# A change to a kernel

A Trainium2 kernel in raw Bass for eight cores. Each change is traced through the code before it is run; then its result is given, and at the end why.

## The inputs

From the reference program:

~~~python
D_MODEL = 1024
BATCH = 4
SEQ = 4096
DEPTH = 1
DEC_BATCH = 16
DEC_SEQ = 16
PAST_LEN = 4096
CHUNK = 64
D_MIX = D_MODEL
D_POOL = D_MIX // 2
D_CONV = D_MIX - D_POOL
POOL_WINDOWS = (2, 4, 8, 16)
N_POOL_GROUPS = len(POOL_WINDOWS)
POOL_GROUP = D_POOL // N_POOL_GROUPS
POOL_HIST = max(POOL_WINDOWS) - 1
CONV_WIDTH = 31
CONV_HIST = CONV_WIDTH - 1
D_IN = 2 * D_POOL + 3 * D_CONV
RMS_EPS = 1e-6
LN_EPS = 1e-5
kernel_name = "hymba_pool_conformer_stream"
def setup_inputs(seed: int = 0) -> dict:
    key = jax.random.key(seed)
    ks = jax.random.split(key, 16)
    f32 = jnp.float32
    nrm = lambda k, s: jax.random.normal(k, s, f32)
    return {
        'x_prompt': nrm(ks[0], (BATCH, SEQ, D_MODEL)),
        'x_sample': nrm(ks[1], (DEC_BATCH, DEC_SEQ, D_MODEL)),
        'cache_pool': nrm(ks[2], (DEPTH, DEC_BATCH, POOL_HIST, D_POOL)),
        'cache_conv': 0.5 * nrm(ks[3], (DEPTH, DEC_BATCH, CONV_HIST, D_CONV)),
        'norm_g': 1.0 + 0.05 * nrm(ks[4], (DEPTH, D_MODEL)),
        'w_in': nrm(ks[5], (DEPTH, D_MODEL, D_IN)) * D_MODEL ** -0.5,
        'pool_mix': nrm(ks[6], (DEPTH, N_POOL_GROUPS, POOL_GROUP, POOL_GROUP)) * POOL_GROUP ** -0.5,
        'pool_scale': 1.0 + 0.1 * nrm(ks[7], (DEPTH, D_POOL)),
        'dw_w': nrm(ks[8], (DEPTH, CONV_WIDTH, D_CONV)) * CONV_WIDTH ** -0.5,
        'dw_b': 0.02 * nrm(ks[9], (DEPTH, D_CONV)),
        'ln_g': 1.0 + 0.05 * nrm(ks[10], (DEPTH, D_CONV)),
        'ln_b': 0.02 * nrm(ks[11], (DEPTH, D_CONV)),
        'pw_w': nrm(ks[12], (DEPTH, D_CONV, D_CONV)) * D_CONV ** -0.5,
        'pw_b': 0.02 * nrm(ks[13], (DEPTH, D_CONV)),
        'w_out': nrm(ks[14], (DEPTH, D_MIX, D_MODEL)) * D_MIX ** -0.5,
        'final_g': 1.0 + 0.05 * nrm(ks[15], (D_MODEL,)),
    }
~~~

## The kernel

This version passes the check below. Parts that the changes do not touch are left out, as marked.

~~~python
import functools
from contextlib import ExitStack
import numpy as np
import concourse.bass as bass
import concourse.mybir as mybir
from concourse.bass_utils import run_bass_kernel_spmd
F32 = mybir.dt.float32
BF16 = mybir.dt.bfloat16
ALU = mybir.AluOpType
AF = mybir.ActivationFunctionType
class Sched:
    def __init__(self, nc):
        self.nc = nc
        self.ops = []
        self.last_w = {}
        self.readers = {}
        self.last_dma = {}
        self.cur_batch = {}
        self.batch_last = {}
        self.over = []
    def op(self, eng, fn, reads=(), writes=(), dma=None, batch=None):
        idx = len(self.ops)
        deps = set()
        for k in reads:
            if k in self.last_w:
                deps.add(self.last_w[k])
        for k in writes:
            if k in self.last_w:
                deps.add(self.last_w[k])
            deps.update(self.readers.get(k, ()))
            if k not in self.last_w:
                for new, olds in self.over:
                    if k.startswith(new):
                        for old in olds:
                            if old in self.last_w:
                                deps.add(self.last_w[old])
                            deps.update(self.readers.get(old, ()))
        same_batch = (batch is not None and self.cur_batch.get(dma) == batch)
        if dma is not None and dma in self.last_dma and not same_batch:
            deps.add(self.last_dma[dma])
        deps.discard(idx)
        self.ops.append(dict(eng=eng, fn=fn, deps=deps, dma=dma, batch=batch))
        if batch is not None:
            self.cur_batch[dma] = batch
            self.batch_last[(dma, batch)] = idx
        if dma is not None:
            self.last_dma[dma] = idx
        for k in writes:
            self.last_w[k] = idx
            self.readers[k] = set()
        for k in reads:
            self.readers.setdefault(k, set()).add(idx)
        return idx
    def emit(self, stack):
# ... lines 55 to 98 left out
        for st in cnt:
            nm = ('d_' + st[1]) if isinstance(st, tuple) else ('e_' + st)
            sems[st] = stack.enter_context(nc.semaphore(nm))
        nwait = 0
        for i, o in enumerate(ops):
# ... lines 104 to 115 left out
            if isinstance(st, tuple):
                ins.then_inc(sems[st], 16)
            elif i in signal:
                ins.then_inc(sems[st], 1)
        return dict(n_ops=len(ops), n_waits=nwait, n_signal=len(signal))
NPH = 16
NQ = 4
TAU = 128
VT = 130
UT = 129
WINS = (2, 4, 8, 16)
NTAP = 31
NG = 64
GCH = 8
NCHUNK = 8
EPS_RMS = 1e-6
EPS_LN = 1e-5
NPP = 153
NHG = 4
NXA = 8
def build_program():
    nc = bass.Bass("TRN2", target_bir_lowering=False)
    def din(name, shape):
        return nc.dram_tensor(name, list(shape), F32, kind="ExternalInput").ap()
    def dout(name, shape):
        return nc.dram_tensor(name, list(shape), F32, kind="ExternalOutput").ap()
# ... lines 142 to 152 left out
    wt_d = din("wtab", (128, NCHUNK, 384))
    pp_d = din("pp", (128, NPP))
    id_d = din("ident", (128, 128))
    yp_d = dout("yp", (2048, 1024))
    ys_d = dout("ys", (32, 1024))
    st_d = dout("states", (128, 540))
    vd_d = nc.dram_tensor("vdram", [NQ, 512, 4 * VT], BF16, kind="Internal").ap()
    base = (nc.sbuf_base + 63) // 64 * 64
    top = nc.sbuf_usable_end
    with ExitStack() as st:
        def at(off, name, shape, dt):
            n = 1
            for s_ in shape[1:]:
                n *= s_
            n *= 2 if dt == BF16 else 4
            off = (off + 31) // 32 * 32
            assert base + off + n <= top, (name, base + off + n, top)
            return nc.alloc_sbuf_tensor_at(name, list(shape), dt, offset=base + off), off + n
        o = 0
        HT, o = at(o, "HT", (128, NQ, 8, 512), BF16)
        z_win = o
        WIN, o = at(o, "WIN", (128, 20, 1024), BF16)
        WOUT, z = at(z_win, "WOUT", (128, 8, 1024), BF16)
# ... lines 176 to 180 left out
        STG = {}
# ... lines 182 to 187 left out
        MIXC = [None, None]
        MIXC[0], z = at(z_vs, "MIXC0", (128, 4, 512), BF16)
        MIXC[1], z = at(z, "MIXC1", (128, 4, 512), BF16)
        assert z <= o
        z_u = o
        U, o = at(o, "U", (128, 4, NPH, UT), F32)
        CO, z = at(z_u, "CO", (128, NPH, 512), F32)
        assert z <= o
        z_a = o
        XA = []
        for k in range(4):
            t, o = at(o, "XA%d" % k, (128, 1024), F32)
            XA.append(t)
        HG = []
        for k in range(NHG):
            t, o = at(o, "HG%d" % k, (128, 1024), BF16)
            HG.append(t)
        THH, o = at(o, "THH", (128, 4, 64), F32)
        SGPH, o = at(o, "SGPH", (128, 4, 32), F32)
        PRODS, o = at(o, "PRODS", (128, 2, 16, NTAP), F32)
        PSA, o = at(o, "PSA", (128, 2, 32), F32)
        ONE, o = at(o, "ONE", (1, 128), F32)
        PSB, o = at(o, "PSB", (128, 2, 32), F32)
        PL, z = at(z_a, "PL", (128, 4, NPH, TAU), BF16)
        z_p = z
        PA, z = at(z, "PA", (128, NPH, UT), F32)
        PB, z = at(z, "PB", (128, NPH, UT), F32)
        o = max(o, z)
        SGC = [None, None]
        SGC[0], z = at(z_p, "SGC0", (128, 4, 512), F32)
        SGC[1], z = at(z, "SGC1", (128, 4, 512), F32)
        assert z <= o
        z_v = o
        VST = [None, None]
        VST[0], o = at(o, "VST0", (128, 4, 4, VT), BF16)
        VST[1], o = at(o, "VST1", (128, 4, 4, VT), BF16)
        TH = [None, None]
        TH[0], o = at(o, "TH0", (128, 512), F32)
        TH[1], o = at(o, "TH1", (128, 512), F32)
        SGP = [None] * 4
        SGP[2], z = at(z_v, "SGP2", (128, 512), F32)
        SGP[3], z = at(z, "SGP3", (128, 512), F32)
        SGP[0], z = at(o - 4096, "SGP0", (128, 512), F32)
        SGP[1], z = at(z, "SGP1", (128, 512), F32)
        assert z <= o
        LNOT, z = at(z_v, "LNOT", (128, 4, 512), BF16)
        LNZH, z = at(z, "LNZH", (32, 512), F32)
        ST, z = at(z, "ST", (128, 540), F32)
        assert z <= o - 4096
        assert z <= o
        z_w = o
        WT = [None] * 4
        for k in range(3):
            WT[k], o = at(o, "WT%d" % k, (128, 24, 128), BF16)
        z = z_w
        for k in range(4, NXA):
            t, z = at(z, "XA%d" % k, (128, 1024), F32)
            XA.append(t)
        XR = [None] * 4
        z = z_w
        for k in range(4):
            XR[k], z = at(z, "XR%d" % k, (128, 1024), F32)
        assert z <= o
        GB, z = at(o, "GB", (128, 1024), F32)
        WT[3], o = at(o, "WT3", (128, 24, 128), BF16)
        WTAB = [None, None]
        WTAB[0], o = at(o, "WTAB0", (128, 24, 16), F32)
        WTAB[1], o = at(o, "WTAB1", (128, 24, 16), F32)
        FGB, z = at(z_win + 24576, "FGB", (128, 1024), F32)
        ID32, o = at(o, "ID32", (128, 128), F32)
        IDB, o = at(o, "IDB", (128, 128), BF16)
        PP, o = at(o, "PP", (128, NPP), F32)
        o = (o + 31) // 32 * 32
        NEGH, o = at(o, "NEGH", (128, 4), F32)
        STAT, o = at(o, "STAT", (128, 72), F32)
        BNS, o = at(o, "BNS", (128, 17, 6), F32)
        MV, o = at(o, "MV", (128, 17, 2), F32)
# ... lines 265 to 273 left out
        XH, o = at(o, "XH", (64, 1024), F32)
        HTH, o = at(o, "HTH", (128, 8, 64), BF16)
        US, o = at(o, "US", (128, 4, 2, 32), F32)
        VS32, o = at(o, "VS32", (128, 4, 2, 48), F32)
        PLS, o = at(o, "PLS", (128, 4, 32), BF16)
        PMW, o = at(o, "PMW", (128, 4, 128), BF16)
        z = 2048
        SGCH, o = at(o, "SGCH", (128, 4, 32), F32)
        COS, o = at(o, "COS", (128, 4, 32), F32)
        MIXPH, o = at(o, "MIXPH", (128, 4, 32), BF16)
        MIXCH, z = at(z, "MIXCH", (128, 4, 32), BF16)
        LNOTH, z = at(z, "LNOTH", (128, 4, 32), BF16)
        o_end = o
        PSB_ = [st.enter_context(nc.psum_tensor("PS%d" % s, [128, 512], F32)) for s in range(8)]
        PSH = [p.bitcast(BF16)[:] for p in PSB_]
        S = Sched(nc)
        k_win = ['WIN%d' % m for m in range(12)]
        k_u = ['U%dq%d' % (c, q) for c in range(4) for q in range(4)] + ['U%dh' % c for c in range(4)]
        k_a = ['XA%d' % k for k in range(NXA)] + ['HG%d' % k for k in range(NHG)] + ['PSA', 'PSB', 'PRS', 'ONE'] + \
            ['THH%d' % c for c in range(4)] + ['SGPH%d' % c for c in range(4)]
        k_v = ['VST%dc%d' % (s, c) for s in range(2) for c in range(4)] + ['VST0h', 'VST1h', 'TH0', 'TH1']
        k_w = ['WT%d_%d' % (s, j) for s in range(4) for j in range(8)]
        k_v0 = ['VST0c%d' % c for c in range(4)] + ['VST0h']
        k_v1 = ['VST1c%d' % c for c in range(4)] + ['VST1h']
        k_h0 = ['HT%d' % p for p in range(4)]
        for p in range(8, 16):
            S.over.append(('HT%d' % p, ['STG%d' % m for m in (8, 9, 10, 11)]))
        for m in (12, 16):
            S.over.append(('WIN%d' % m, ['STG%d' % i for i in (0, 4, 1, 5)]))
        for q in range(4):
            S.over.append(('VS%d' % q, ['STG%d' % i for i in (2, 6, 3, 7)]))
        for new, olds in (
                ('WOUT', k_win), ('PWW', k_win), ('DWB', k_win),
                ('MIXC', ['VS%d' % q for q in range(4)]), ('CO', k_u),
                ('PL', k_a), ('PA', k_a), ('PB', k_a), ('SGC', ['PA', 'PB']),
                ('SGP0', ['TH0']), ('SGP1', ['TH1']), ('SGP2', k_v0), ('SGP3', k_v0),
                ('LNOT', k_v0 + ['SGP2', 'SGP3']), ('LNZH', k_v0 + k_v1), ('XR', k_w),
                ('WT0_', ['XA%d' % k for k in range(4, NXA)]), ('WT1_', ['XA%d' % k for k in range(4, NXA)]),
                ('WT2_', ['XA%d' % k for k in range(4, NXA)]), ('WT3_', ['GB']), ('STO', k_v1),
                ('FGB', ['WIN12']),
                ('JUNKB', k_h0),
                ('MIXCH', k_h0), ('THLNO', k_h0), ('T16', [])):
            S.over.append((new, olds))
        held = set()
        cnt = dict(ps=0, hg=0, th=0, sgp=0, lt=0)
        def psum():
            while cnt['ps'] % 8 in held:
                cnt['ps'] += 1
            i = cnt['ps'] % 8
            cnt['ps'] += 1
            return i, 'PS%d' % i
        def r3(ap, a):
            return ap.rearrange("p (a b) -> p a b", a=a)
        def load(dst, src, key, chan, eng='sp', extra=()):
            S.op(eng, lambda e: e.dma_start(out=dst, in_=src), writes=[key] + list(extra), dma=chan)
        def act(out, in_, func, reads, writes, **kw):
            S.op('act', lambda e: e.activation(out=out, in_=in_, func=func, **kw), reads=reads, writes=writes)
        def tt(out, a, b, op, reads, writes, eng='dve'):
            S.op(eng, lambda e: e.tensor_tensor(out=out, in0=a, in1=b, op=op), reads=reads, writes=writes)
        def ts(out, a, s1, op0, reads, writes, s2=None, op1=None, eng='dve'):
            if op1 is None:
                S.op(eng, lambda e: e.tensor_scalar(out=out, in0=a, scalar1=s1, scalar2=None, op0=op0),
                     reads=reads, writes=writes)
            else:
                S.op(eng, lambda e: e.tensor_scalar(out=out, in0=a, scalar1=s1, scalar2=s2, op0=op0, op1=op1),
                     reads=reads, writes=writes)
        def stt(out, a, s, b, op0, op1, reads, writes):
            S.op('dve', lambda e: e.scalar_tensor_tensor(out=out, in0=a, scalar=s, in1=b, op0=op0, op1=op1),
                 reads=reads, writes=writes)
        def mm(out, lhsT, rhs, start, stop, reads, writes):
            S.op('pe', lambda e: e.matmul(out, lhsT=lhsT, rhs=rhs, start=start, stop=stop),
                 reads=reads, writes=writes)
        def tr(out, in_, ident, reads, writes):
            S.op('pe', lambda e: e.transpose(out=out, in_=in_, identity=ident), reads=reads, writes=writes)
        MU, MVB, MVA, MGP, MGC = 8, 0, 4, 12, 16
        wkey = {}
        def load_win(lo, hi, chan):
            for m in range(lo, hi):
                wkey[m] = 'WIN%d' % lo
            S.op('pool', lambda e: e.dma_start(out=WIN[:, lo:hi, :],
                                               in_=win_d[:, lo:hi].rearrange("p m k c -> p m (k c)")),
                 writes=['WIN%d' % lo], dma=chan)
        def stage_win(m, eng):
            load(STG[m][:], win_d[:, m].rearrange("p k c -> p (k c)"), 'STG%d' % m, 'w%d' % m, eng)
        def cast_win(m, eng):
            wkey[m] = 'WIN%d' % m
            S.op(eng, lambda e: e.tensor_copy(out=WIN[:, m, :], in_=STG[m][:]), reads=['STG%d' % m],
                 writes=['WIN%d' % m])
        def wk(m, k):
            return WIN[:, m, k * 128:(k + 1) * 128]
        xt_d = xp_d.rearrange("(t p) d -> p t d", p=NPH)
        def load_x(p, eng='sp'):
            s = p % NXA
            load(XA[s][:], xt_d[p], 'XA%d' % s, 'xa%d' % s, eng)
# ... lines 368 to 375 left out
        def stat(i, kind):
            c = i * 4 + kind
            return STAT[:, c:c + 1], 'ST%d' % c
        def rms(i, xt, xk, a, npart, junk, junkk):
            ss, ssk = stat(i, a)
            rs, rsk = stat(i, a + 1)
            S.op('act', lambda e: e.activation(out=junk, in_=xt, func=AF.Square, scale=1.0 / 32.0,
                                               accum_out=ss[0:npart, :]),
                 reads=[xk, 'STAT'], writes=[ssk, junkk])
            ts(ss[0:npart, :], ss[0:npart, :], EPS_RMS, ALU.add, [ssk], [ssk])
            tt(rs[0:npart, :], ss[0:npart, :], NEGH[0:npart, 0:1], ALU.pow, [ssk, 'NEGH', 'STAT'], [rsk], eng='pool')
            return rs, rsk
        def pre(p):
            n = 64 if p == 'h' else 128
            i = 16 if p == 'h' else p
            xt = XH[0:64, :] if p == 'h' else XA[p % NXA][:]
            xk = 'XH' if p == 'h' else 'XA%d' % (p % NXA)
            h = cnt['hg'] % NHG
            cnt['hg'] += 1
            rs, rsk = rms(i, xt, xk, 0, n, HG[h][0:n, :], 'HG%d' % h)
            hg_of[p] = h
            stt(HG[h][0:n, :], xt, rs[0:n, :], GB[0:n, :], ALU.mult, ALU.mult, [xk, rsk, 'GB'], ['HG%d' % h])
        def trans(p):
            n = 64 if p == 'h' else 128
            h = hg_of[p]
            b, bk = psum()
            for k in range(8):
                tr(PSH[b][:, k * n:(k + 1) * n], HG[h][0:n, k * 128:(k + 1) * 128], IDB[0:n, 0:n],
                   ['HG%d' % h, 'IDB'], [bk])
            if p == 'h':
                act(HTH[:], r3(PSH[b][:, 0:512], 8), AF.Copy, [bk], ['HTH'])
            else:
                q, pq = p // 4, p % 4
                act(HT[:, q, :, pq * 128:(pq + 1) * 128], r3(PSH[b], 8), AF.Copy, [bk], ['HT%d' % p])
        def proj(q, m):
# ... lines 411 to 419 left out
            return PSB_[b], bk
        def u_unit(q, c):
            acc, bk = proj(q, MU + c)
            if q == 'h':
                act(US[:, c, :, 16:32], r3(acc[:, 0:32], 2), AF.Copy, [bk], ['USn%d' % c])
                act(U[:, c, :, 0:1], acc[:, 32:64].rearrange("p (a b) -> p a b", b=2)[:, :, 1:2], AF.Copy,
                    [bk], ['U%dh' % c])
            else:
                act(U[:, c, 4 * q:4 * q + 4, 1:UT], r3(acc[:], 4), AF.Copy, [bk], ['U%dq%d' % (c, q)])
        def u_tiles(q):
            bs = [psum() for _ in range(4)]
            held.update(b for b, _ in bs)
            def tile(j, cs=(0, 1, 2, 3)):
                for c in cs:
                    for k in range(8):
                        mm(PSB_[bs[c][0]][:, j * 128:(j + 1) * 128], wk(MU + c, k),
                           HT[:, q, k, j * 128:(j + 1) * 128], k == 0, k == 7, [wkey[MU + c], 'HT%d' % (4 * q + j)],
                           [bs[c][1]])
            def out():
                for c in range(4):
                    act(U[:, c, 4 * q:4 * q + 4, 1:UT], r3(PSB_[bs[c][0]][:], 4), AF.Copy, [bs[c][1]],
                        ['U%dq%d' % (c, q)])
                    held.discard(bs[c][0])
            return tile, out
        def v_unit(q, c):
            acc, bk = proj(q, MVB + c)
            if q == 'h':
                act(THH[:, c, :], acc[:, 0:64], AF.Tanh, [bk], ['THH%d' % c], scale=0.5)
                acc2, bk2 = proj(q, MVA + c)
                stt(VS32[:, c, :, 32:48], r3(THH[:, c, 0:32], 2), 1.0, r3(acc2[:, 0:32], 2), ALU.add, ALU.mult,
                    [bk2, 'THH%d' % c], ['VSn%d' % c])
                stt(VH[:, c, :, :], THH[:, c, 32:64].rearrange("p (a b) -> p a b", b=2), 1.0,
                    acc2[:, 32:64].rearrange("p (a b) -> p a b", b=2), ALU.add, ALU.mult,
                    [bk2, 'THH%d' % c], ['VH%d' % c])
                return
            t = cnt['th'] % 2
            cnt['th'] += 1
            act(TH[t][:], acc[:], AF.Tanh, [bk], ['TH%d' % t], scale=0.5)
            acc2, bk2 = proj(q, MVA + c)
            s = q % 2
            th3, ac3 = r3(TH[t][:], 4), r3(acc2[:], 4)
            stt(VST[s][:, c, :, 2:VT], th3, 1.0, ac3, ALU.add, ALU.mult, [bk2, 'TH%d' % t], ['VST%dc%d' % (s, c)])
            v32 = V32T[:, c, :].rearrange("p (t a) -> p a t", t=2)[:, 4 * q:4 * q + 4, :]
            stt(v32, th3[:, :, 126:128], 1.0, ac3[:, :, 126:128], ALU.add, ALU.mult,
                [bk2, 'TH%d' % t], ['V32T%d_%d' % (q, c)])
        def v_halo(q):
            s = q % 2
            S.op('pool', lambda e: e.tensor_copy(out=VST[s][:, :, :, 0:2], in_=VH[:, :, 4 * q:4 * q + 4, :]),
                 reads=['VH%d' % c for c in range(4)], writes=['VST%dh' % s])
        def v_shuffle(q):
            s = q % 2
            S.op('sp', lambda e: e.dma_start(
                out=vd_d[q].rearrange("(c p) x -> p c x", p=128), in_=VST[s][:].rearrange("p c a x -> p c (a x)")),
                reads=['VST%dc%d' % (s, c) for c in range(4)] + ['VST%dh' % s], writes=['VD%d' % q], dma='vw%d' % s)
            S.op('sp', lambda e: e.dma_start(
                out=VS[32 * q:32 * q + 32, :, :],
                in_=vd_d[q].rearrange("(g j) (a x) -> (j a) g x", j=8, a=4)),
                reads=['VD%d' % q], writes=['VS%d' % q], dma='vr%d' % s)
        def add(out, a, b, rd, wr):
            tt(out, a, b, ALU.add, rd, wr)
        def pool_init():
            for t, k in ((PA, 'PA'), (PB, 'PB')):
                S.op('dve', lambda e, t=t: e.memset(t[:, :, 0:1], 0.0), writes=[k])
        def pool_group(c):
            uk = ['U%dq%d' % (c, q) for q in range(4)] + ['U%dh' % c]
            u3 = U[:, c]
            bufs = [(PA[:], 'PA'), (PB[:], 'PB')]
            items = []
            src, sk = u3, uk
            k = 1
            def level(dst, dk, src, sk, k):
                add(dst[:, k:16, :], src[:, k:16, :], src[:, 0:16 - k, :], sk, [dk])
                add(dst[:, 0:k, 1:UT], src[:, 0:k, 1:UT], src[:, 16 - k:16, 0:TAU], sk, [dk])
            def last(src, sk):
                stt(PL[:, c, :, :], src[:, :, 1:UT], 1.0 / WINS[c], u3[:, :, 1:UT], ALU.mult, ALU.subtract,
                    sk + uk, ['PL%d' % c])
                tt(T16[:], src[:, :, 1:2].rearrange("p a b -> p (a b)"), INV[:, c, :], ALU.mult,
                   sk + ['INV%d' % c], ['T16'])
                tt(PL[:, c, :, 0:1].rearrange("p a b -> p (a b)"), T16[:],
                   u3[:, :, 1:2].rearrange("p a b -> p (a b)"), ALU.subtract, ['T16'] + uk, ['PL%d' % c])
            n = 0
            while k < WINS[c]:
                dst, dk = bufs[n % 2]
                n += 1
                items.append(functools.partial(level, dst, dk, src, sk, k))
                src, sk = dst, [dk]
                k *= 2
            items.append(functools.partial(last, src, sk))
            return items
        def pool_sample():
            for m, w in enumerate(WINS):
                uk = ['USn%d' % m, 'USh%d' % m]
                us = US[:, m]
                src, sk = us, uk
                bufs = [(PSA, 'PSA'), (PSB, 'PSB')]
                k = 1
                n = 0
                lo = 16 - (w - 1)
                while k < w:
                    dst, dk = bufs[n % 2]
                    n += 1
                    lo += k
                    add(dst[:, :, lo:32], src[:, :, lo:32], src[:, :, lo - k:32 - k], sk, [dk])
                    src, sk = dst, [dk]
                    k *= 2
                assert lo == 16
                stt(r3(PLS[:, m, :], 2), src[:, :, 16:32], 1.0 / w, us[:, :, 16:32], ALU.mult, ALU.subtract,
                    sk + uk, ['PLS%d' % m])
        def gp_unit(q, c):
            acc, bk = proj(q, MGP + c)
            b, pk = psum()
            if q == 'h':
                act(SGPH[:, c, :], acc[:, 0:32], AF.Silu, [bk], ['SGPH%d' % c])
                mm(PSB_[b][:, 0:32], PMW[:, c, :], PLS[:, c, :], True, True, ['PMW', 'PLS%d' % c], [pk])
                stt(MIXPH[:, c, :], PSB_[b][:, 0:32], PP[:, c:c + 1], SGPH[:, c, :], ALU.mult, ALU.mult,
                    [pk, 'PP', 'SGPH%d' % c], ['MIXPH%d' % c])
                return
            s = cnt['sgp'] % 4
            cnt['sgp'] += 1
            act(SGP[s][:], acc[:], AF.Silu, [bk], ['SGP%d' % s])
            plq = PL[:, c, 4 * q:4 * q + 4, :].rearrange("p a b -> p (a b)")
            mm(PSB_[b][:], PMW[:, c, :], plq, True, True, ['PMW', 'PL%d' % c], [pk])
            stt(plq, PSB_[b][:], PP[:, c:c + 1], SGP[s][:], ALU.mult, ALU.mult,
                [pk, 'PP', 'SGP%d' % s], ['MIXP%d_%d' % (q, c)])
        def load_wt(ch):
            load(WTAB[ch % 2][:].rearrange("p a b -> p (a b)"), wt_d[:, ch, :], 'WTAB%d' % (ch % 2),
                 'wtab%d' % (ch % 2))
        def build_wt(ch, js=range(8)):
            s = ch % 4
            for j in js:
                act(WT[s][:, :, j * 16:(j + 1) * 16], WTAB[ch % 2][:], AF.Copy, ['PP', 'WTAB%d' % (ch % 2)],
                    ['WT%d_%d' % (s, j)], scale=PP[:, 13 + j:14 + j])
            if 7 in js and ch + 2 < NCHUNK:
                load_wt(ch + 2)
        vsk = ['VS%d' % q for q in range(4)]
        def conv_chunk(ch):
            s = ch % 4
            for hf in range(2):
                b, bk = psum()
                for gl in range(4):
                    g = ch * 8 + hf * 4 + gl
                    for bb in range(3):
                        mm(PSB_[b][:, gl * 128:(gl + 1) * 128], VS[:, g, 2 - bb:2 - bb + 128],
                           WT[s][:, (hf * 4 + gl) * 3 + bb, :], bb == 0, bb == 2,
                           vsk + ['WT%d_%d' % (s, j) for j in range(8)], [bk])
                c0 = (ch * 8 + hf * 4) * 8
                tt(CO[:, :, c0:c0 + 32], PSB_[b][:].rearrange("p (c t) -> p t c", t=16),
                   DWB[:, c0:c0 + 32].unsqueeze(1).to_broadcast([128, 16, 32]),
                   ALU.add, [bk, 'DWB'], ['CO%d_%d' % (ch, hf)])
        cok = ['CO%d_%d' % (ch, hf) for ch in range(8) for hf in range(2)]
        def conv_sample(cs):
            for c in cs:
                dw = PP[:, 21 + 31 * c:21 + 31 * c + 31]
                for s in range(2):
                    row = VS32[:, c, s, 2:33]
                    win = bass.AP(row.tensor, row.offset, [list(row.ap[0]), [1, 16], [1, NTAP]])
                    tt(PRODS[:, s], win, dw.unsqueeze(1).to_broadcast([128, 16, NTAP]), ALU.mult,
                       ['VSn%d' % c, 'VSh%d' % c, 'PP'], ['PRS'])
                S.op('dve', lambda e, c=c: e.tensor_reduce(
                    out=COS[:, c, :], in_=PRODS[:].rearrange("p s t k -> p (s t) k"),
                    axis=mybir.AxisListType.X, op=ALU.add),
                    reads=['PRS'], writes=['CS%d' % c])
                ts(COS[:, c, :], COS[:, c, :], 0.5, ALU.mult, ['CS%d' % c, 'PP'], ['CS%d' % c],
                   s2=PP[:, 4 + c:5 + c], op1=ALU.add)
# ... lines 584 to 591 left out
        def ln_rs(i, w, n, mk, rk, nk):
# ... lines 593 to 595 left out
            stt(nm, MV[0:n, i:i + w, 0:1].rearrange("p a b -> p (a b)"), -1.0, rs, ALU.mult, ALU.mult, [mk, rk], [nk])
        def ln_apply_p(q, pq):
            p = 4 * q + pq
            act(CO[:, p, :], CO[:, p, :], AF.Identity, cok + ['RLN%d' % q, 'NMR%d' % q], ['CZ%d' % p],
                scale=RLN[:, p:p + 1], bias=NMR[:, p:p + 1])
        def ln_apply(q):
            for pq in range(4):
                ln_apply_p(q, pq)
# ... lines 604 to 629 left out
        def pw(q):
# ... lines 631 to 633 left out
            for m in range(4):
# ... lines 635 to 640 left out
                stt(dst, PSB_[b][:, 0:n], PP[:, 8 + m:9 + m], sg, ALU.add, ALU.mult,
                    [bk, 'PP', ('SGCH_%d' % m if q == 'h' else 'SGC%s_%d' % (s, m))], [('MIXCH_%d' % m if q == 'h' else 'MIXC%s_%d' % (s, m))] )
        def gc_unit(q, m):
            acc, bk = proj(q, MGC + m)
            if q == 'h':
                act(SGCH[:, m, :], acc[:, 0:32], AF.Silu, [bk], ['SGCH_%d' % m])
            else:
                act(SGC[q % 2][:, m, :], acc[:], AF.Silu, [bk], ['SGC%d_%d' % (q % 2, m)])
        def load_xr(p):
            s = p % 4
            load(XR[s][:], xt_d[p], 'XR%d' % s, 'xr%d' % s, 'sp')
        def out_mm(p, nh):
            b, bk = psum()
            n = 32 if p == 'h' else 128
            for e_ in range(8):
                if p == 'h':
                    lh = MIXPH[:, e_, :] if e_ < 4 else MIXCH[:, e_ - 4, :]
                    lk = 'MIXPH%d' % e_ if e_ < 4 else 'MIXCH_%d' % (e_ - 4)
                else:
                    q, pq = p // 4, p % 4
                    if e_ < 4:
                        lh, lk = PL[:, e_, p, :], 'MIXP%d_%d' % (q, e_)
                    else:
                        lh, lk = MIXC[q % 2][:, e_ - 4, pq * 128:(pq + 1) * 128], 'MIXC%d_%d' % (q % 2, e_ - 4)
                mm(PSB_[b][0:n, :], lh, WOUT[:, e_, nh * 512:(nh + 1) * 512], e_ == 0, e_ == 7, [lk, 'WOUT'], [bk])
            xr, xk = (XH[0:32, :], 'XH') if p == 'h' else (XR[p % 4][:], 'XR%d' % (p % 4))
            tt(xr[:, nh * 512:(nh + 1) * 512], PSB_[b][0:n, :], xr[:, nh * 512:(nh + 1) * 512], ALU.add,
               [bk, xk], [xk])
        def fin(p):
            n = 32 if p == 'h' else 128
            i = 16 if p == 'h' else p
            xr, xk = (XH[0:32, :], 'XH') if p == 'h' else (XR[p % 4][:], 'XR%d' % (p % 4))
            return rms(i, xr, xk, 2, n, JUNKB[0:n, :], 'JUNKB')
        def fin2(p, rs, rsk):
            n = 32 if p == 'h' else 128
            xr, xk = (XH[0:32, :], 'XH') if p == 'h' else (XR[p % 4][:], 'XR%d' % (p % 4))
            stt(xr, xr, rs[0:n, :], FGB[0:n, :], ALU.mult, ALU.mult, [xk, rsk, 'FGB'], [xk])
            if p == 'h':
                S.op('sp', lambda e: e.dma_start(out=ys_d, in_=xr), reads=[xk], writes=['o_ys'], dma='st_s')
            else:
                S.op('sp', lambda e: e.dma_start(
                    out=yp_d.rearrange("(t p) d -> p t d", p=NPH)[p], in_=xr),
                    reads=[xk], writes=['o_yp%d' % p], dma='st%d' % (p % 4))
        def cache_in():
            load(US[:].rearrange("p c s t -> p (c s t)"), cpool_d, 'USh0', 'c_sta', 'sp',
                 ['USh%d' % c for c in range(1, 4)] + ['USn%d' % c for c in range(4)])
            load(VS32[:].rearrange("p c s t -> p (c s t)"), cconv_d, 'VSh0', 'c_stb', 'sp',
                 ['VSh%d' % c for c in range(1, 4)] + ['VSn%d' % c for c in range(4)])
            vh = ['VSh%d' % c for c in range(4)]
            ts(VS32[:], VS32[:], 2.0, ALU.mult, vh, vh + ['VSn%d' % c for c in range(4)], eng='pool')
        def state_out():
            def put(a, shape, src, scale, reads, key):
                n = 1
                for s_ in shape:
                    n *= s_
                dst = ST[:, a:a + n]
                dst = dst.rearrange("p (c t) -> p c t", c=4) if len(shape) == 2 else \
                    dst.rearrange("p (c s t) -> p c s t", c=4, s=2)
                if scale is None:
                    S.op('pool', lambda e: e.tensor_copy(out=dst, in_=src), reads=reads, writes=[key])
                else:
                    ts(dst, src, scale, ALU.mult, reads, [key], eng='pool')
            put(60, (4, 2, 15), US[:, :, :, 17:32], None, ['USn%d' % c for c in range(4)], 'STO1')
            put(300, (4, 2, 30), VS32[:, :, :, 18:48], 0.5,
                ['VSn%d' % c for c in range(4)] + ['VSh%d' % c for c in range(4)], 'STO3')
            put(0, (4, 15), U[:, :, 1:16, TAU:UT].rearrange("p c a b -> p c (a b)"), None,
                ['U%dq%d' % (c, q) for c in range(4) for q in range(4)], 'STO0')
            put(180, (4, 30), V32T[:, :, 2:32], 0.5, ['V32T%d_%d' % (q, c) for c in range(4) for q in range(4)], 'STO2')
            S.op('sp', lambda e: e.dma_start(out=st_d, in_=ST[:]), reads=['STO%d' % i for i in range(4)],
                 writes=['o_st'], dma='st_a')
        JUNKB = at(0, "JUNKB", (128, 1024), BF16)[0]
        S.op('pool', lambda e: e.memset(NEGH[:], -0.5), writes=['NEGH'])
        S.op('pool', lambda e: e.memset(STAT[:], 0.0), writes=['STAT'])
        S.op('pool', lambda e: e.iota(IOT[:], [[1, 16]], base=0, channel_multiplier=0,
                                      allow_small_or_imprecise_dtypes=True), writes=['IOT'])
        load(XH[0:1, :], ng_d, 'GROW', 'c_gb')
        load_x(0)
        load(ID32[:], id_d, 'ID32', 'c_id', 'act')
        stage_win(8, 'sp')
        stage_win(9, 'sp')
        load_x(1)
        stage_win(10, 'sp')
        stage_win(11, 'sp')
        load_x(2)
        load_x(3)
        for m in (0, 4, 1, 5, 2, 6):
            stage_win(m, 'sp')
        load_x(4)
        load_x(5)
        stage_win(3, 'sp')
        stage_win(7, 'sp')
        load_x(6)
        load_x(7)
        S.op('dve', lambda e: e.tensor_copy(out=IDB[:], in_=ID32[:]), reads=['ID32'], writes=['IDB'])
        gain()
        utile, uout = u_tiles(0)
        pre(0)
        cast_win(8, 'dve')
        cast_win(9, 'dve')
# ... lines 740 to 744 left out
        trans(1)
        pre(2)
        utile(0, (2, 3))
        trans(2)
        pre(3)
        utile(1)
        trans(3)
        utile(2)
        utile(3)
        uout()
        load_x(8)
        load_x(9)
        load(XH[:], xh_d, 'XH', 'c_xh', 'sp', ['GROW'])
        load_x(10)
        load_x(11)
        S.op('sp', lambda e: e.dma_start(out=PP[:], in_=pp_d), writes=['PP'], dma='c_pp')
        for m in (0, 4, 1, 5, 2, 6):
            cast_win(m, 'pool')
        v_unit(0, 0)
        v_unit(0, 1)
        pre(4)
        v_unit(0, 2)
        pre(5)
        cast_win(3, 'pool')
        cast_win(7, 'pool')
        utile, uout = u_tiles(1)
        trans(4)
        utile(0)
        trans(5)
        utile(1)
        pre(6)
        v_unit(0, 3)
        pre(7)
        trans(6)
        utile(2)
        trans(7)
        utile(3)
        uout()
        cache_in()
        for p in range(12, 16):
            load_x(p)
        pre(8)
        v_unit(1, 0)
        pre(9)
        v_unit(1, 1)
        pre('h')
        trans(8)
        pre(10)
        v_unit(1, 2)
        trans(9)
        trans('h')
        pre(11)
        v_unit('h', 0)
        v_unit('h', 1)
        v_unit(1, 3)
        v_unit('h', 2)
        v_unit('h', 3)
        v_halo(0)
        v_shuffle(0)
        v_halo(1)
        v_shuffle(1)
        S.op('pool', lambda e: e.dma_start(out=PMW[:], in_=pmw_d), writes=['PMW'], dma='wpm')
        load_win(12, 16, 'wgp')
        load_win(16, 20, 'wgc')
        trans(10)
        pre(12)
        trans(11)
        pre(13)
        u_unit(2, 0)
        u_unit(2, 1)
        trans(12)
        pre(14)
        u_unit(2, 2)
        trans(13)
        pre(15)
        u_unit(2, 3)
        for c in range(4):
            u_unit('h', c)
        load_wt(0)
        load_wt(1)
        trans(14)
        trans(15)
        pool_sample()
        ts(CNT[:], IOT[:], PP[:, 12:13], ALU.add, ['IOT', 'PP'], ['CNT'], s2=1.0, op1=ALU.add)
        for m, w in enumerate(WINS):
            ts(INV[:, m, :], CNT[:], float(w), ALU.min, ['CNT'], ['INV%d' % m])
            S.op('dve', lambda e, m=m: e.reciprocal(out=INV[:, m, :], in_=INV[:, m, :]),
                 reads=['INV%d' % m], writes=['INV%d' % m])
        conv_sample((0, 1))
        for c in (3, 2, 1, 0):
            u_unit(3, c)
            if c < 2:
                for i in (c, c + 2):
                    gp_unit('h', i)
                    gc_unit('h', i)
        conv_sample((2, 3))
        pool_init()
        pg = iter([x for c in (3, 2, 1, 0) for x in pool_group(c)])
        def pooling(n):
            for _ in range(n):
                f = next(pg, None)
                if f is not None:
                    f()
        pooling(1)
        v_halo(2)
        for c in range(4):
            v_unit(2, c)
            build_wt(c // 2, range(4 * (c % 2), 4 * (c % 2) + 4))
            pooling(1)
        v_shuffle(2)
        v_halo(3)
        for c in range(4):
            v_unit(3, c)
            build_wt(2 + c // 2, range(4 * (c % 2), 4 * (c % 2) + 4))
            pooling(1)
        v_shuffle(3)
        state_out()
        load(DWB[:], rows_d[0:1, :].partition_broadcast(128), 'DWB', 'c_sta')
        for q in range(4):
            gp_unit(q, 3)
            pooling(1)
        for q in range(4):
            gp_unit(q, 2)
            pooling(1)
        pooling(20)
        S.op('pool', lambda e: e.dma_start(out=PWW[:], in_=pww_d), reads=['VS3'], writes=['PWW'], dma='wpm')
        S.op('pool', lambda e: e.dma_start(out=WOUT[:], in_=wout_d), reads=['VS3'], writes=['WOUT'], dma='wgp')
        ch = 0
        for c in (1, 0):
            for q in range(4):
                conv_chunk(ch)
                gp_unit(q, c)
                if ch + 4 < NCHUNK:
                    build_wt(ch + 4)
                ch += 1
        load(FGB[:], fg_d.partition_broadcast(128), 'FGB', 'c_stb')
        for p in range(4):
            load_xr(p)
        ln_stats(0)
        for m in range(4):
            gc_unit(0, m)
        ln_apply(0)
        ln_h()
        ln_stats(1)
        for m in range(3):
            gc_unit(1, m)
        lno_trans(0)
        gc_unit(1, 3)
        pw(0)
        ln_apply_p(1, 0)
        ln_apply_p(1, 1)
        ln_apply_p(1, 2)
        pend = None
        def fin_pend():
            fin2(*pend)
            if pend[0] != 'h' and pend[0] + 4 < NPH:
                load_xr(pend[0] + 4)
        for q in range(4):
            for pq in range(4):
                p = 4 * q + pq
                out_mm(p, 0)
                if pend is not None:
                    fin_pend()
                out_mm(p, 1)
                pend = (p,) + fin(p)
                if q < 2:
                    gc_unit(q + 2, pq)
                if p == 1:
                    lno_trans_h()
                if p == 2:
                    pw('h')
                if pq == 1 and q < 3:
                    lno_trans(q + 1)
                if pq == 2 and q < 3:
                    pw(q + 1)
                if q < 3 and pq == 0:
                    ln_apply_p(q + 1, 3)
                if q < 2 and pq == 1:
                    ln_stats(q + 2)
                if q < 2 and pq >= 2:
                    ln_apply_p(q + 2, pq - 2)
                if q < 2 and pq == 3:
                    ln_apply_p(q + 2, 2)
            if q == 1:
                out_mm('h', 0)
                fin_pend()
                out_mm('h', 1)
                pend = ('h',) + fin('h')
        fin_pend()
        outs = ['o_ys', 'o_st']
        outs += ['o_yp%d' % p for p in range(NPH)]
        S.op('sp', None, reads=outs)
        info = S.emit(st)
        info['sbuf'] = base + o_end
        info['top'] = top
    return nc, info
_CACHE = {}
def _get_program():
    if 'nc' not in _CACHE:
        _CACHE['nc'], _CACHE['info'] = build_program()
    return _CACHE['nc']
def _pack_pp(inp, pos0):
    pp = np.zeros((128, NPP), np.float32)
    def col4(v):
        return np.ascontiguousarray(np.asarray(v, np.float32).reshape(4, 128).T)
    pp[:, 0:4] = col4(inp['pool_scale'][0])
    pp[:, 4:8] = col4(inp['dw_b'][0])
# ... lines 952 to 957 left out
    pp[:, 149:153] = col4(inp['ln_b'][0])
    pp[:, 21:145] = dw.T.reshape(4, 128, NTAP).transpose(1, 0, 2).reshape(128, 4 * NTAP)
    return pp
def _wtab(dw):
# ... lines 962 to 970 left out
    ch = 8 * g[None, :] + j[:, None]
# ... lines 972 to 978 left out
def _rows(a, *dims):
    return a.reshape((128, 4) + dims).transpose(2, 3, 1, 0).reshape(dims + (512,))
# ... lines 981 to 998 left out
        wtab=_wtab(inp['dw_w'][0]),
# ... lines 1000 to 1010 left out
        m.update(xp=xp, xh=xh,
                 cpool=_channels(cpool[2 * c:2 * c + 2], 32, 1),
                 cconv=_channels(cconv[2 * c:2 * c + 2], 48, 2),
                 pp=_pack_pp(inp, float(s * 2048)))
# ... lines 1015 to 1027 left out
        st = np.asarray(r[c]['states'])
# ... lines 1029 to 1035 left out
~~~

## The check

Each version is built for the chip and then run in the instruction-level simulator with its race detector on. The run must end, and the outputs must be finite and agree with the reference within bounds. A version can fail by a data race, a semaphore race, a deadlock, NaN or inf, wrong values, a read of memory that it has not written, or a refusal by the build. The simulator fills memory that was never written with NaN and refuses most reads of bytes that still belong to an earlier tile.

## Change 1, to the kernel above

~~~diff
--- before.py
+++ after.py
@@ -204,7 +204,6 @@
             HG.append(t)
         THH, o = at(o, "THH", (128, 4, 64), F32)
         SGPH, o = at(o, "SGPH", (128, 4, 32), F32)
-        PRODS, o = at(o, "PRODS", (128, 2, 16, NTAP), F32)
         PSA, o = at(o, "PSA", (128, 2, 32), F32)
         ONE, o = at(o, "ONE", (1, 128), F32)
         PSB, o = at(o, "PSB", (128, 2, 32), F32)
@@ -232,7 +231,7 @@
         assert z <= o
         LNOT, z = at(z_v, "LNOT", (128, 4, 512), BF16)
         LNZH, z = at(z, "LNZH", (32, 512), F32)
-        ST, z = at(z, "ST", (128, 540), F32)
+        ST, z = at(max(z, z_v + 6144), "ST", (128, 540), F32)
         assert z <= o - 4096
         assert z <= o
         z_w = o
@@ -249,10 +248,13 @@
             XR[k], z = at(z, "XR%d" % k, (128, 1024), F32)
         assert z <= o
         GB, z = at(o, "GB", (128, 1024), F32)
+        z = o
         WT[3], o = at(o, "WT3", (128, 24, 128), BF16)
-        WTAB = [None, None]
-        WTAB[0], o = at(o, "WTAB0", (128, 24, 16), F32)
-        WTAB[1], o = at(o, "WTAB1", (128, 24, 16), F32)
+        PRODS, z = at(z, "PRODS", (128, 2, 16, NTAP), F32)
+        WTAB = [None] * 4
+        for k in range(3):
+            WTAB[k], o = at(o, "WTAB%d" % k, (128, 24, 16), F32)
+        WTAB[3], z = at(z_v + 4160, "WTAB3", (128, 24, 16), F32)
         FGB, z = at(z_win + 24576, "FGB", (128, 1024), F32)
         ID32, o = at(o, "ID32", (128, 128), F32)
         IDB, o = at(o, "IDB", (128, 128), BF16)
@@ -289,7 +291,7 @@
         S = Sched(nc)
         k_win = ['WIN%d' % m for m in range(12)]
         k_u = ['U%dq%d' % (c, q) for c in range(4) for q in range(4)] + ['U%dh' % c for c in range(4)]
-        k_a = ['XA%d' % k for k in range(NXA)] + ['HG%d' % k for k in range(NHG)] + ['PSA', 'PSB', 'PRS', 'ONE'] + \
+        k_a = ['XA%d' % k for k in range(NXA)] + ['HG%d' % k for k in range(NHG)] + ['PSA', 'PSB', 'ONE'] + \
             ['THH%d' % c for c in range(4)] + ['SGPH%d' % c for c in range(4)]
         k_v = ['VST%dc%d' % (s, c) for s in range(2) for c in range(4)] + ['VST0h', 'VST1h', 'TH0', 'TH1']
         k_w = ['WT%d_%d' % (s, j) for s in range(4) for j in range(8)]
@@ -307,10 +309,10 @@
                 ('MIXC', ['VS%d' % q for q in range(4)]), ('CO', k_u),
                 ('PL', k_a), ('PA', k_a), ('PB', k_a), ('SGC', ['PA', 'PB']),
                 ('SGP0', ['TH0']), ('SGP1', ['TH1']), ('SGP2', k_v0), ('SGP3', k_v0),
-                ('LNOT', k_v0 + ['SGP2', 'SGP3']), ('LNZH', k_v0 + k_v1), ('XR', k_w),
+                ('LNOT', k_v0 + ['SGP2', 'SGP3']), ('WTAB3', k_v1), ('LNZH', k_v0 + k_v1 + ['WTAB3']), ('XR', k_w),
                 ('WT0_', ['XA%d' % k for k in range(4, NXA)]), ('WT1_', ['XA%d' % k for k in range(4, NXA)]),
-                ('WT2_', ['XA%d' % k for k in range(4, NXA)]), ('WT3_', ['GB']), ('STO', k_v1),
-                ('FGB', ['WIN12']),
+                ('WT2_', ['XA%d' % k for k in range(4, NXA)]), ('WT3_', ['GB', 'PRS']), ('PRS', ['GB']), ('STO', k_v1),
+                ('FGB', ['WIN12']), ('XF', ['HT%d' % p for p in range(16)]),
                 ('JUNKB', k_h0),
                 ('MIXCH', k_h0), ('THLNO', k_h0), ('T16', [])):
             S.over.append((new, olds))
@@ -541,16 +543,15 @@
             mm(PSB_[b][:], PMW[:, c, :], plq, True, True, ['PMW', 'PL%d' % c], [pk])
             stt(plq, PSB_[b][:], PP[:, c:c + 1], SGP[s][:], ALU.mult, ALU.mult,
                 [pk, 'PP', 'SGP%d' % s], ['MIXP%d_%d' % (q, c)])
+        wslot = (0, 1, 2, 0, 1, 2, 3, 0)
         def load_wt(ch):
-            load(WTAB[ch % 2][:].rearrange("p a b -> p (a b)"), wt_d[:, ch, :], 'WTAB%d' % (ch % 2),
-                 'wtab%d' % (ch % 2))
+            i = wslot[ch]
+            load(WTAB[i][:].rearrange("p a b -> p (a b)"), wt_d[:, ch, :], 'WTAB%d' % i, 'wtab%d' % i)
         def build_wt(ch, js=range(8)):
-            s = ch % 4
+            s, i = ch % 4, wslot[ch]
             for j in js:
-                act(WT[s][:, :, j * 16:(j + 1) * 16], WTAB[ch % 2][:], AF.Copy, ['PP', 'WTAB%d' % (ch % 2)],
+                act(WT[s][:, :, j * 16:(j + 1) * 16], WTAB[i][:], AF.Copy, ['PP', 'WTAB%d' % i],
                     ['WT%d_%d' % (s, j)], scale=PP[:, 13 + j:14 + j])
-            if 7 in js and ch + 2 < NCHUNK:
-                load_wt(ch + 2)
         vsk = ['VS%d' % q for q in range(4)]
         def conv_chunk(ch):
             s = ch % 4
@@ -671,6 +672,66 @@
             i = 16 if p == 'h' else p
             xr, xk = (XH[0:32, :], 'XH') if p == 'h' else (XR[p % 4][:], 'XR%d' % (p % 4))
             return rms(i, xr, xk, 2, n, JUNKB[0:n, :], 'JUNKB')
+        def last_two():
+            def part(p, i, lo, n):
+                q, pq = p // 4, p % 4
+                b, bk = psum()
+                for e_ in range(8):
+                    if e_ < 4:
+                        lh, lk = PL[:, e_, p, :], 'MIXP%d_%d' % (q, e_)
+                    else:
+                        lh, lk = MIXC[q % 2][:, e_ - 4, pq * 128:(pq + 1) * 128], 'MIXC%d_%d' % (q % 2, e_ - 4)
+                    mm(PSB_[b][:, 0:n], lh, WOUT[:, e_, lo:lo + n], e_ == 0, e_ == 7, [lk, 'WOUT'], [bk])
+                return b, bk
+            def add_sq(p, i, lo, n, b, bk, sc):
+                xr, xk = XR[p % 4], 'XR%d' % (p % 4)
+                sl = slice(lo, lo + n)
+                pk = '%s_%d' % (xk, i)
+                tt(xr[:, sl], PSB_[b][:, 0:n], xr[:, sl], ALU.add, [bk, xk], [pk])
+                ss, ssk = STAT[:, sc + i:sc + i + 1], 'SSL%d' % (sc + i)
+                S.op('act', lambda e: e.activation(
+                    out=JUNKB[:, sl], in_=xr[:, sl], func=AF.Square, scale=1.0 / 32.0, accum_out=ss),
+                    reads=[pk, 'STAT'], writes=[ssk, 'JUNKB'])
+            def root(sc, n, rc):
+                a = STAT[:, sc:sc + 1]
+                stt(a, a, EPS_RMS, STAT[:, sc + 1:sc + 2], ALU.add, ALU.add,
+                    ['SSL%d' % sc, 'SSL%d' % (sc + 1)], ['SSL%d' % sc])
+                return a
+            def pw_(sc, rc):
+                tt(STAT[:, rc:rc + 1], STAT[:, sc:sc + 1], NEGH[:, 0:1], ALU.pow,
+                   ['SSL%d' % sc, 'NEGH', 'STAT'], ['RSL%d' % rc], eng='pool')
+                return STAT[:, rc:rc + 1], 'RSL%d' % rc
+            p, l = NPH - 2, NPH - 1
+            out = yp_d.rearrange("(t p) d -> p t d", p=NPH)
+            x14, x15 = XR[p % 4], XR[l % 4]
+            k14 = ['XR%d_%d' % (p % 4, i) for i in range(2)]
+            k15 = ['XR%d_%d' % (l % 4, i) for i in range(3)]
+            a = part(p, 0, 0, 512)
+            add_sq(p, 0, 0, 512, *a, 58)
+            fin_pend()
+            a = part(p, 1, 512, 512)
+            add_sq(p, 1, 512, 512, *a, 58)
+            a = part(l, 0, 0, 512)
+            root(58, 2, 62)
+            r14, r14k = pw_(58, 62)
+            add_sq(l, 0, 0, 512, *a, 68)
+            a = part(l, 1, 512, 256)
+            add_sq(l, 1, 512, 256, *a, 68)
+            a = part(l, 2, 768, 256)
+            add_sq(l, 2, 768, 256, *a, 68)
+            tt(XF[:], x15[:, 0:512], FGB[:, 0:512], ALU.mult, [k15[0], 'FGB'], ['XF'])
+            root(68, 2, 66)
+            tt(STAT[:, 68:69], STAT[:, 68:69], STAT[:, 70:71], ALU.add, ['SSL68', 'SSL70'], ['SSL68'])
+            r15, r15k = pw_(68, 66)
+            stt(x14[:], x14[:], r14, FGB[:], ALU.mult, ALU.mult, k14 + [r14k, 'FGB'], k14)
+            S.op('sp', lambda e: e.dma_start(out=out[p], in_=x14[:]), reads=k14, writes=['o_yp%d' % p], dma='st%d' % (p % 4))
+            act(x15[:, 0:512], XF[:], AF.Copy, ['XF', r15k], k15[:1], scale=r15)
+            stt(x15[:, 512:1024], x15[:, 512:1024], r15, FGB[:, 512:1024], ALU.mult, ALU.mult,
+                k15[1:] + [r15k, 'FGB'], k15[1:])
+            S.op('act', lambda e: e.dma_start(out=out[l][:, 0:512], in_=x15[:, 0:512]), reads=k15[:1],
+                 writes=['o_yl0'], dma='stl0')
+            S.op('sp', lambda e: e.dma_start(out=out[l][:, 512:1024], in_=x15[:, 512:1024]), reads=k15[1:],
+                 writes=['o_yl1'], dma='stl1')
         def fin2(p, rs, rsk):
             n = 32 if p == 'h' else 128
             xr, xk = (XH[0:32, :], 'XH') if p == 'h' else (XR[p % 4][:], 'XR%d' % (p % 4))
@@ -709,6 +770,7 @@
             S.op('sp', lambda e: e.dma_start(out=st_d, in_=ST[:]), reads=['STO%d' % i for i in range(4)],
                  writes=['o_st'], dma='st_a')
         JUNKB = at(0, "JUNKB", (128, 1024), BF16)[0]
+        XF = at(8192, "XF", (128, 512), F32)[0]
         S.op('pool', lambda e: e.memset(NEGH[:], -0.5), writes=['NEGH'])
         S.op('pool', lambda e: e.memset(STAT[:], 0.0), writes=['STAT'])
         S.op('pool', lambda e: e.iota(IOT[:], [[1, 16]], base=0, channel_multiplier=0,
@@ -767,77 +829,71 @@
         pre(5)
         cast_win(3, 'pool')
         cast_win(7, 'pool')
+        trans(4)
+        trans(5)
+        v_unit(0, 3)
+        pre(6)
+        pre(7)
+        for p in range(12, 14):
+            load_x(p)
         utile, uout = u_tiles(1)
-        trans(4)
+        trans(6)
         utile(0)
-        trans(5)
         utile(1)
-        pre(6)
-        v_unit(0, 3)
-        pre(7)
-        trans(6)
+        pre(8)
+        trans(7)
+        pre(9)
+        for p in range(14, 16):
+            load_x(p)
+        cache_in()
         utile(2)
-        trans(7)
         utile(3)
         uout()
-        cache_in()
-        for p in range(12, 16):
-            load_x(p)
-        pre(8)
+        trans(8)
+        pre('h')
         v_unit(1, 0)
-        pre(9)
+        trans(9)
+        pre(10)
+        pre(11)
         v_unit(1, 1)
-        pre('h')
-        trans(8)
-        pre(10)
-        v_unit(1, 2)
-        trans(9)
         trans('h')
-        pre(11)
+        trans(10)
+        pre(12)
+        pre(13)
         v_unit('h', 0)
         v_unit('h', 1)
-        v_unit(1, 3)
-        v_unit('h', 2)
-        v_unit('h', 3)
-        v_halo(0)
-        v_shuffle(0)
-        v_halo(1)
-        v_shuffle(1)
+        trans(11)
         S.op('pool', lambda e: e.dma_start(out=PMW[:], in_=pmw_d), writes=['PMW'], dma='wpm')
         load_win(12, 16, 'wgp')
         load_win(16, 20, 'wgc')
-        trans(10)
-        pre(12)
-        trans(11)
-        pre(13)
-        u_unit(2, 0)
-        u_unit(2, 1)
-        trans(12)
         pre(14)
-        u_unit(2, 2)
-        trans(13)
-        pre(15)
-        u_unit(2, 3)
+        v_unit('h', 2)
+        v_unit('h', 3)
         for c in range(4):
             u_unit('h', c)
+        v_halo(0)
+        v_shuffle(0)
+        u_unit(2, 0)
+        trans(12)
+        u_unit(2, 1)
+        pre(15)
+        trans(13)
+        u_unit(2, 2)
         load_wt(0)
         load_wt(1)
+        load_wt(2)
         trans(14)
+        u_unit(2, 3)
         trans(15)
+        v_unit(1, 2)
         pool_sample()
         ts(CNT[:], IOT[:], PP[:, 12:13], ALU.add, ['IOT', 'PP'], ['CNT'], s2=1.0, op1=ALU.add)
         for m, w in enumerate(WINS):
             ts(INV[:, m, :], CNT[:], float(w), ALU.min, ['CNT'], ['INV%d' % m])
             S.op('dve', lambda e, m=m: e.reciprocal(out=INV[:, m, :], in_=INV[:, m, :]),
                  reads=['INV%d' % m], writes=['INV%d' % m])
-        conv_sample((0, 1))
-        for c in (3, 2, 1, 0):
-            u_unit(3, c)
-            if c < 2:
-                for i in (c, c + 2):
-                    gp_unit('h', i)
-                    gc_unit('h', i)
-        conv_sample((2, 3))
+        u_unit(3, 3)
+        u_unit(3, 2)
         pool_init()
         pg = iter([x for c in (3, 2, 1, 0) for x in pool_group(c)])
         def pooling(n):
@@ -846,18 +902,33 @@
                 if f is not None:
                     f()
         pooling(1)
+        v_unit(1, 3)
+        v_halo(1)
+        v_shuffle(1)
+        pooling(1)
+        u_unit(3, 1)
+        u_unit(3, 0)
+        pooling(1)
         v_halo(2)
         for c in range(4):
             v_unit(2, c)
+            gp_unit('h', c)
+            gc_unit('h', c)
             build_wt(c // 2, range(4 * (c % 2), 4 * (c % 2) + 4))
+            if c % 2:
+                load_wt(3 + c // 2)
             pooling(1)
         v_shuffle(2)
         v_halo(3)
         for c in range(4):
             v_unit(3, c)
+            conv_sample((c,))
             build_wt(2 + c // 2, range(4 * (c % 2), 4 * (c % 2) + 4))
             pooling(1)
         v_shuffle(3)
+        load_wt(5)
+        load_wt(7)
+        load_wt(6)
         state_out()
         load(DWB[:], rows_d[0:1, :].partition_broadcast(128), 'DWB', 'c_sta')
         for q in range(4):
@@ -902,6 +973,9 @@
         for q in range(4):
             for pq in range(4):
                 p = 4 * q + pq
+                if p == NPH - 2:
+                    last_two()
+                    break
                 out_mm(p, 0)
                 if pend is not None:
                     fin_pend()
@@ -930,9 +1004,8 @@
                 fin_pend()
                 out_mm('h', 1)
                 pend = ('h',) + fin('h')
-        fin_pend()
         outs = ['o_ys', 'o_st']
-        outs += ['o_yp%d' % p for p in range(NPH)]
+        outs += ['o_yl0', 'o_yl1'] + ['o_yp%d' % p for p in range(NPH - 1)]
         S.op('sp', None, reads=outs)
         info = S.emit(st)
         info['sbuf'] = base + o_end
~~~

### Trace

1. Hunks in the diff's order.
 a. PRODS leaves the region at `z_a`; PSA, ONE and PSB move down.
 b. ST gets a floor at `z_v + 6144`.
 c. PRODS is placed at the start of WT3 (and GB); WTAB becomes four buffers, WTAB3 at `z_v + 4160`.
 d. 'PRS' leaves `k_a`.
 e. `S.over` gains WTAB3, PRS, XF, and new olds for WT3_ and LNZH.
 f. `load_wt`/`build_wt` use `wslot`; the reload inside `build_wt` is gone.
 g. `last_two` handles tiles 14 and 15 with XF, STAT 58..70 and three store channels.
 h. XF at offset 8192, inside HT.
 i. The schedule is reordered: pre/trans/load_x, `v_unit(1, 2)`, `v_unit(1, 3)`, the 'h' gate units, `conv_sample`, `load_wt`.
 j. The tail breaks out at p = 14 and `outs` is renamed.

2. Layout at `z_a`. XA0..3 take 0..16384, HG0..3 16384..24576, THH 24576..25600, SGPH 25600..26112, PSA 26112..26368, ONE ..26880, PSB ..27136. The overlay is PL 0..16384, PA 16384..24640 (16·129·4 = 8256 bytes), PB 24640..32896. `o = max(o, z)` is 32896 both before and after, so `z_v` does not move. Could PB reach past live small buffers? SGPH, PSA, ONE and PSB all lie inside PB, so they must be finished with before the first PB write, or be ordered against each later one.

3. Layout at `z_v`. VST0 is 0..4160 and VST1 4160..8320, then TH. WTAB3 (1536 bytes) is 4160..5696, LNOT 0..4096, LNZH 4096..6144, ST 6144..8304. WTAB3 meets VST1 and LNZH only; `('WTAB3', k_v1)` and `('LNZH', k_v0 + k_v1 + ['WTAB3'])` name both, and `load_wt(6)` follows `v_shuffle(3)`. ST stays clear of WTAB3. This region holds. SBUF grows by 1536 bytes (WTAB2); the total cannot be formed because lines are left out.

4. WTAB rotation. Slots for chunks 0..7 are 0,1,2,0,1,2,3,0. `load_wt(3)` comes after chunk 0 is built (c = 1) and `load_wt(4)` after chunk 1 (c = 3). Chunks 5 and 7 load into slots 2 and 0 after chunks 2 and 3 are built. The WTAB keys carry the reader edges, so no table is replaced early.

5. HG and XA rotation with the new order. `pre` runs 4,5,6,7,8,9,h,10,11,12,13,14,15 over four slots. `pre(8)` reuses tile 4's slot after `trans(4)`; `pre('h')` reuses 6's after `trans(6)`; `pre(13)` reuses h's after `trans('h')`; `pre(15)` reuses 11's after `trans(11)`. The loads of 12..15 follow pre 4..7. Closed by the HG and XA keys together with the calls' order.

6. The moved 'h' gate units. Formerly `gp_unit('h', i)` ran in the `u_unit(3, c)` loop, ahead of `pool_init()`. Now `gp_unit('h', c)` sits in the loop after `pool_init()` and three `pooling(1)` calls. It issues `act(SGPH[:, c, :], acc[:, 0:32], AF.Silu, [bk], ['SGPH%d' % c])`. Does anything tie that write to PB?
 Keys: 'SGPH0' has no earlier writer, so `over` is scanned with `k.startswith(new)`. 'SGPH0' starts with none of 'SGP0', 'SGP1', 'SGP2', 'SGP3' or 'PB'. The `('PB', k_a)` entry acts only on PB's first write, the `pool_init` memset, when no SGPH key exists yet. No key edge arises in either direction.

7. The instructions at that place. Group 3 has window 16: level k=1 writes PA, k=2 writes PB, k=4 reads PB and writes PA, k=8 reads PA and writes PB.
 Queue order on DVE: k=1, the `v_unit(1, 3)` stts, k=2, k=4, the `v_unit(2, 0)` stts, the MIXPH0 stt, k=8.
 Queue order on ACT: copies for `u_unit(3, 3)` and `u_unit(3, 2)`, the tanh of `v_unit(1, 3)`, copies for `u_unit(3, 1)` and `u_unit(3, 0)`, the tanh of `v_unit(2, 0)`, then Silu into SGPH0.
 SGPH0 is bytes 25600..25728, which is PB bytes 960..1088, elements 240..271: row 1 columns 111..128 and row 2 columns 0..13. The k=2 level writes them and k=4 reads them.

8. Could an indirect wait order Silu after k=4? Its only read is `bk`. Taking one bank per `proj` call (partly left out), the allocations are u33, u32, v13 (two), u31, u30, v20 (two), then the gate's accumulator. With eight banks and none held, it reuses the bank of u33, whose reader is an ACT copy. The tanh of `v_unit(2, 0)` waits for TH's previous user two units back, `v_unit(1, 2)`, whose stts precede k=1 on DVE. Neither route passes k=2 or k=4. The engines have independent instruction streams and synchronize only through semaphores, as the Trainium skill's architecture overview states. The ACT write to PB bytes therefore races with DVE's k=2 writes and k=4 reads. Later trips repeat the pattern: SGPH1 is written while the k=8 level and the following `last` have PB in use.

9. PRODS over WT3. PRODS covers the first 3968 of WT3's 6144 bytes. In the `v_unit(3, c)` loop, c = 2 runs `conv_sample((2,))` then `build_wt(3, range(0, 4))`, which writes WT3_0..3; the `('WT3_', ['GB', 'PRS'])` entry orders that after the c = 2 use. At c = 3 `conv_sample((3,))` writes 'PRS' again. 'PRS' is already in `last_w`, so `over` is skipped and no WT3 edge is made. `build_wt(3, range(4, 8))` does not rewrite columns 0..63. Is this also a race? The `v_unit(3, 3)` stt on DVE waits for a tanh queued on ACT behind those weight writes, so an indirect order may exist; the products then still replace weights for about the first 15 of 24 rows. Conv chunk 3 would get wrong taps, so this is a second fault, of values at least.

10. The tail. XF (8192..10240) has its HT olds. The STAT columns end at 70, below 72. Column 66 is reused from the 'h' tile, whose `pow` on Pool is waited for by `fin2('h')` on DVE, ahead of the DVE add that the new Pool `pow` waits for. The split keys `XR2_0` and so on read 'XR2' after its load, and the final wait names 'o_yl0' and 'o_yl1'. The ACT, DVE and Pool operands there are all in SBUF or are PSUM reads by DVE; `tt` takes one PSUM input. Nothing fails here.

11. Weighing. Two faults stand: SGPH written inside live PB with no ordering (steps 6 to 8), and PRODS overwriting built WT3 columns (step 9). The first is met earlier in the program, is independent of timing as an ordering fault, and is what a race detector looks for. `emit` is left out, but it only has the deps built by `op`, and none names this pair. The forecast is a data race between the Silu into SGPH0 and the pooling levels on PB, with wrong values behind it.

Verdict before the run: it fails with a data race (chance of passing: 3 in 100).

### Result

The version failed with a data race.

~~~text
RaceCondition: Single-core race (core 0)
WRITE(SGPH_74) without proper synchronization with prior op READ(PB_80) which is DVE instruction #96, but this WRITE is only synchronized with DVE instructions through #64.
Prior Instruction I-1153 : DVE TensorTensor wait:S[e_dve]>=70 out=[dt.float32@PA_79_set+516:[[2064, 128], [1, 1548]]] in=[dt.float32@PB_80_set+516:[[2064, 128], [1, 1548]], dt.float32@PB_80_set:[[2064, 128], [1, 1548]]] op=AluOpType.add  update:S[e_dve]++1
Current Instruction I-1189 : ACT Activation wait:S[e_pe]>=66 out=[dt.float32@SGPH_74_set:[[128, 128], [1, 32]]] in=[dt.float32@PS1_set:[[512, 128], [1, 32]], 0, 1, 0] func=ActivationFunctionType.Silu  update:S[e_act]++1
~~~

## Trying a fix

Steps 6 to 8 found this: I-1189 is the Silu into SGPH_74, synchronized with DVE through #64; I-1153 is the k=4 level, DVE #96, reading PB_80. SGPH needs bytes outside live PB. Step 9's PRODS over built WT3 columns is mended too.

~~~diff
--- before.py
+++ after.py
@@ -204,5 +204,4 @@
             HG.append(t)
         THH, o = at(o, "THH", (128, 4, 64), F32)
-        SGPH, o = at(o, "SGPH", (128, 4, 32), F32)
         PSA, o = at(o, "PSA", (128, 2, 32), F32)
         ONE, o = at(o, "ONE", (1, 128), F32)
@@ -251,4 +250,5 @@
         z = o
         WT[3], o = at(o, "WT3", (128, 24, 128), BF16)
+        SGPH = at(z + 4096, "SGPH", (128, 4, 32), F32)[0]
         PRODS, z = at(z, "PRODS", (128, 2, 16, NTAP), F32)
         WTAB = [None] * 4
@@ -293,5 +293,6 @@
         k_u = ['U%dq%d' % (c, q) for c in range(4) for q in range(4)] + ['U%dh' % c for c in range(4)]
         k_a = ['XA%d' % k for k in range(NXA)] + ['HG%d' % k for k in range(NHG)] + ['PSA', 'PSB', 'ONE'] + \
-            ['THH%d' % c for c in range(4)] + ['SGPH%d' % c for c in range(4)]
+            ['THH%d' % c for c in range(4)]
+        k_sgph = ['SGPH%d' % c for c in range(4)]
         k_v = ['VST%dc%d' % (s, c) for s in range(2) for c in range(4)] + ['VST0h', 'VST1h', 'TH0', 'TH1']
         k_w = ['WT%d_%d' % (s, j) for s in range(4) for j in range(8)]
@@ -312,5 +313,5 @@
                 ('LNOT', k_v0 + ['SGP2', 'SGP3']), ('WTAB3', k_v1), ('LNZH', k_v0 + k_v1 + ['WTAB3']), ('XR', k_w),
                 ('WT0_', ['XA%d' % k for k in range(4, NXA)]), ('WT1_', ['XA%d' % k for k in range(4, NXA)]),
-                ('WT2_', ['XA%d' % k for k in range(4, NXA)]), ('WT3_', ['GB', 'PRS']), ('PRS', ['GB']), ('STO', k_v1),
+                ('WT2_', ['XA%d' % k for k in range(4, NXA)]), ('WT3_', ['GB', 'PRS'] + k_sgph), ('PRS', ['GB']), ('STO', k_v1),
                 ('FGB', ['WIN12']), ('XF', ['HT%d' % p for p in range(16)]),
                 ('JUNKB', k_h0),
@@ -923,5 +924,5 @@
         for c in range(4):
             v_unit(3, c)
-            conv_sample((c,))
+            conv_sample(((0,), (1,), (2, 3), ())[c])
             build_wt(2 + c // 2, range(4 * (c % 2), 4 * (c % 2) + 4))
             pooling(1)
~~~

SGPH takes bytes 4096 to 4608 of WT3, past GB's 4096 and PRODS' 3968, so it costs no space. Each first WT3_ write now waits for the SGPH readers, which precede it in program order. Both remaining sample convolutions finish before chunk 3's weights are built, so PRODS never lands on them. The reordered schedule and the new tail show no other missing edge, but left-out lines, among them the wait builder, could hide one. Chance of passing: 85 in 100.

The patched version passed the check.

The pass confirms the pair: SGPH and PB no longer share bytes, so the patch cures the race. That moving `conv_sample` was needed is not proven, as no run tested that hunk alone. SGPH now lies in WT3, so its first writes also wait for the gate's readers. The change's gate order stays; the last sample convolution gives up its later place, one trip on. The patched version was not run on a chip.

## Why change 1 failed

The deciding rule is the code's key table: in `op`, `over` is consulted only where `k not in self.last_w`. For the reported pair it is consulted, at the first write of 'SGPH0', but no entry's first name is a prefix of that key, so the Silu gets no edge to PB's readers; the `('PB', k_a)` entry was used up at the `pool_init` memset. The Trainium skill's architecture overview adds that engines synchronize only through semaphores, and that unsynchronized access to the same memory is a real hazard.

Before the change the 'h' gate units ran ahead of `pool_init()`, so the `k_a` entry ordered PB after them. After the change neither side is ordered, so a chip could corrupt pooled sums or the gate; this was not run.

The trace in hindsight. The forecast was right. Steps 6 to 8 decided it.

One figure in step 9 is inexact: "about the first 15 of 24 rows". PRODS is 3968 bytes and a WT3 row 256, so it covers 15 full rows plus 128 bytes; columns 0..63, which `build_wt(3, range(4, 8))` does not rewrite, are hit in 16 rows. Its second fault stands in the code, but no run showed it. The patched version lacks it, since all four sample convolutions now precede the first WT3 build.

Step 8 guessed one bank per `proj`, whose body is mostly left out; the result confirms the lack of a wait. The tail of step 10 survives in the patched version.

To carry over. When a unit is moved past the first write of a buffer that overlays its scratch, check whether the overlap table names the pair in the new direction too; an entry consulted only at a key's first write does not protect later ones.
